# A change to a kernel

A Trainium2 kernel in raw Bass. Each change is traced through the code before it is run; then its result is given, and at the end why.

## The inputs

From the reference program:

~~~python
D_MODEL = 1024
BATCH = 1
SEQ = 512
DEPTH = 1
HEAD_DIM = 64
N_HEADS_NSA = 8
N_KV_NSA = 2
GROUP_NSA = N_HEADS_NSA // N_KV_NSA
N_HEADS_FOX = 8
MIX_WIDTH = (N_HEADS_NSA + N_HEADS_FOX) * HEAD_DIM
NSA_Q_W = N_HEADS_NSA * HEAD_DIM
NSA_KV_W = N_KV_NSA * HEAD_DIM
FOX_W = N_HEADS_FOX * HEAD_DIM
PROJ_SIZES = (NSA_Q_W, NSA_KV_W, NSA_KV_W, NSA_KV_W, NSA_KV_W, NSA_KV_W, NSA_KV_W,
              3 * N_HEADS_NSA, FOX_W, FOX_W, FOX_W, N_HEADS_FOX)
IN_WIDTH = sum(PROJ_SIZES)
D_FF = 2816
D_PLE = 256
ROPE_THETA = 500000.0
ROT_DIM = HEAD_DIM // 4
CMP_BLOCK = 32
CMP_STRIDE = 16
CMP_HIDDEN = 256
SEL_BLOCK = 64
SEL_TOPK = 16
WINDOW = 512
NSA_Q_BLOCK = 32
FOX_Q_BLOCK = 128
FORCED_SCORE = 1e6
EPS = 1e-6
NEG = -1e30
N_META = 16
HGRN_HEADS = 8
HGRN_EXPAND = 128
HGRN_FDIM = HGRN_HEADS * HGRN_EXPAND
HGRN_VDIM = D_MODEL
HGRN_HEAD_V = HGRN_VDIM // HGRN_HEADS
CONV_DIM = D_MODEL
CONV_WIDTH = 3
FFN_CONV_WIDTH = 3
CHUNK = 64
IN_TOTAL = sum(IN_SIZES)
def setup_inputs(seed=0):
    out = dict(first_inputs(seed))
    for name, value in second_inputs(seed + 1).items():
        if name != "x":
            out[name + "_2"] = value
    return out
def setup_inputs(seed=0):
    import zlib
    import numpy as np
    out = dict(_drawn_inputs(seed))
    spreads = {}
    factors = {'q_norm_nsa': 2.757,
     'k_norm_cmp': 3.819,
     'k_norm_slc': 5.796,
     'k_norm_win': 6.628,
     'cmp_pos_k': 8.0,
     'cmp_pos_v': 3.469,
     'ffn2_norm': 3.491,
     'ple_gate_norm': 6.872,
     'ple_norm': 2.844,
     'lb_param_2': 8.0,
     'attn_norm_w_2': 4.246,
     'hgrn_norm_w_2': 61.747,
     'ffn_norm_w_2': 26.692,
     'ffn_conv_b_2': 40.075,
     'final_norm_w_2': 7.79}
    for name, (base, spread) in spreads.items():
        noise = np.random.default_rng([zlib.crc32(name.encode()), seed]).standard_normal(out[name].shape)
        drawn = base * np.exp(spread * noise) if base else spread * noise
        out[name] = jnp.asarray(drawn.astype(out[name].dtype))
    for name, factor in factors.items():
        out[name] = (out[name] * factor).astype(out[name].dtype)
    return out
~~~

## The kernel

This version passes the check below. Parts that the changes do not touch are left out, as marked.

~~~python
from contextlib import ExitStack
import concourse.bass as bass
from concourse import mybir
F32 = mybir.dt.float32
F32R = mybir.dt.float32r
BF16 = mybir.dt.bfloat16
U8 = mybir.dt.uint8
ACT = mybir.ActivationFunctionType
ALU = mybir.AluOpType
AX_X = mybir.AxisListType.X
P = 128
D = 1024
KD = D // P
S = 512
M = 16
T = M + S
TT = S // P
F = 2816
FT = F // P
HD = 64
NH = 8
NKV = 2
# ... lines 23 to 36 left out
U_QA, U_KC, U_VC, U_KS, U_VS, U_KW, U_VW, U_QF, U_KF, U_VF = 0, 4, 5, 6, 7, 8, 9, 10, 14, 18
U_N = 22
# ... lines 39 to 56 left out
ROWS = [
    [("ffn1_norm", 8), ("mix_norm", 8), ("ffn2_norm", 8), ("ple_gate_norm", 8), ("ple_norm", 8),
     ("out_norm_nsa", 4), ("out_norm_fox", 4), ("attn_norm_w_2", 8), ("ffn_norm_w_2", 8),
     ("ffn_conv_b_2", 22), ("hgrn_norm_w_2", 1)],
    [("conv_w_2", 24), ("ffn_conv_w_2", 66), ("lb_param_2", 16)],
    [("cmp_pos_k", 16), ("cmp_pos_v", 16), ("final_norm_w_2", 8)],
]
HEAD_ROWS = ["q_norm_nsa", "k_norm_slc", "k_norm_win", "q_norm_fox", "k_norm_fox", "k_norm_cmp"]
NROWS = [sum(n for _, n in r) for r in ROWS]
NROWS[2] += len(HEAD_ROWS)
def column(name, c=0):
    for t, rows in enumerate(ROWS):
        at = 0
        for n, k in rows:
            if n == name:
                return t, at + c
            at += k
        if t == 2:
            return t, at + HEAD_ROWS.index(name)
    raise KeyError(name)
def raw_count(u):
    return 16 * (u // 2 + 1) + (32 if u >= GATE_UNIT and u % 2 == GATE_UNIT % 2 else 0)
def used_count(u):
    return 1 + 2 * (u + 1) + 6 * sum(u >= w for w in (W_DN1 + 10, W_DN2 + 10, W_PLP, W_DN3 + 10))
CMP, FOX = 2, 3
BRANCHES = (0, 1, FOX)
BLOCKS = (0, 3, 1, 2)
STEPS = [step for n in range(NH) for step in [(n, 0, CMP)] + [(n, i, b) for i in BLOCKS for b in BRANCHES]]
# ... lines 85 to 92 stand in the diff
    return 5 + n % 2
def slot(s):
    n, i, b = STEPS[s]
    return len(BRANCHES) * i + BRANCHES.index(b)
def tile0(first):
    return used_count(first - 1) if first else 1
SMALL = 5
SLOTS = [(lv, g) for lv in range(-1, LEVELS) for g in range(2)]
SLOT_AT = {3 + 7 * k // 5: step for k, step in enumerate(SLOTS)}
SCORES_AT = 31
HALVES = 32
META_LEVELS = range(-1, 4)
def slot_count(lv, g):
    return 2 * (lv + 1) + g + 1
def copy_count(lv, g):
    return 2 * (lv - SMALL) + g + 1
def meta_updates(lv):
    return 1 if lv < 0 else 3 if 2 << lv < M else 1
def level_updates():
    n, ready, decayed, meta = 0, {}, {}, {}
    for lv, g in SLOTS:
        n += 2 if 0 <= lv < LEVELS - 1 else 1
        ready[lv, g] = n
        if 0 <= lv < LEVELS - 1:
            n += 1
            decayed[lv, g] = n
        if g == 0 and lv - 2 in META_LEVELS:
            n += meta_updates(lv - 2)
# ... lines 121 to 131 left out
def build(nc, a, out):
    ctx = ExitStack()
    with ctx:
# ... lines 135 to 141 left out
        def at(name, shape, off, dt=F32):
            return nc.alloc_sbuf_tensor_at(name, shape, dt, offset=base + off)
# ... lines 144 to 149 left out
        XN = area(2 * KD * T * 4)
        xh = at("xh", [P, KD, T], XN, F32R)
        xl = at("xl", [P, KD, T], XN + KD * T * 4, F32R)
# ... lines 153 to 170 left out
        cols = sb("cols", [P, 3, P])
        ones1 = sb("ones1", [P, 1])
        epsc = sb("epsc", [P, 1])
        warm = sb("warm", [P, 4])
        negones = sb("negones", [FL0 + NH, P])
        headsel = sb("headsel", [FL0 + NH, NH])
        forget_b = sb("forget_b", [FL0 + NH, 1])
        rbs = sb("rbs", [P, T])
        std = sb("std", [P, 112])
        rstd = sb("rstd", [P, 112])
        lb = sb("lb", [P, 2, 8])
        lbt = sb("lbt", [P, 4, 8])
        ttm = sb("ttm", [P, 2, VH, 8])
        decay8 = sb("decay8", [P, VH])
        Vm = sb("Vm", [P, 2, P])
        AR = area(2 * FT * S * 4)
        act_h = at("act_h", [P, FT, S], AR, F32R)
        act_l = at("act_l", [P, FT, S], AR + FT * S * 4, F32R)
        x_tok = at("x_tok", [P, TT, D], AR)
        meta_tok = at("meta_tok", [M, D], AR + 16384)
        rows_t = at("rows_t", [P, 3, P], AR + 20480)
        levels_f = at("levels_f", [P, 6, 32], AR + 22528)
        causal_f = at("causal_f", [P, P], AR + 26624)
        cmpneg_f = at("cmpneg_f", [P, TT, 32], AR + 27136)
        uT = at("uT", [P, U_N, S], AR)
        R2 = AR + U_N * S * 4
        w1 = at("w1", [P, 2, 16, CH], R2)
        blk = at("blk", [P, 2, 16, NKV, 32], R2 + 32768)
# ... lines 199 to 205 stand in the diff
        kcsq = at("kcsq", [P, 64], R2 + 42240)
        kcr = at("kcr", [P, 64], R2 + 42496)
        vcmp = at("vcmp", [P, NKV, TT, HD], AR + U_KS * S * 4)
        cstat = sb("cstat", [P, 4, 2 * TT])
        gsig = at("gsig", [P, TT, 24], R2 + 43264)
        w2 = at("w2", [P, 2, 2, HD], R2 + 43776)
        stat = at("stat", [P, 4, 12], R2 + 44800)
        otok = at("otok", [P, TT, D], XN + 4096)
        qs = at("qs", [P, 2, S], AR + U_KC * S * 4, F32R)
        FOX_SLOT = (W_OUT1 + 1) % 2
        kfox = whi[:, FOX_SLOT, :].rearrange("p (e x s) -> p e x s", e=2, x=2)
        qfox = wlo[:, FOX_SLOT, 0:2 * S].rearrange("p (e s) -> p e s", e=2)
# ... lines 218 to 224 stand in the diff
        mixl = at("mixl", [P, KD, T], AR + KD * T * 4, F32R)
        plxh = at("plxh", [P, KD, T], AR + 45056, F32R)
        plxl = at("plxl", [P, KD, T], AR + 45056 + KD * T * 4, F32R)
        out2h = at("out2h", [P, KD, T], AR + 16896, F32R)
        out2l = at("out2l", [P, KD, T], AR, F32R)
        rbsq = at("rbsq", [P, T], TMP + 3 * T * 4)
        gateT = at("gateT", [P, KD, S], AR)
        eT = at("eT", [P, KD, T], XN + KD * T * 4)
        p_tok = at("p_tok", [P, TT, DP], COS)
        p_h = at("p_h", [P, 2, S], COS, F32R)
        p_l = at("p_l", [P, 2, S], XN, F32R)
        LEFT = AR + 71168
        Q = at("Q", [P, VH, T], AR)
        YB = at("YB", [P, KD, T], AR)
        Fg = at("Fg", [P, VH, T], AR + 16896)
        V = at("V", [P, TT + 1, D], AR + 50688)
        GA = at("GA", [P, KD, T], AR + 33792)
        K = at("K", [P, VH, T], AR + 50688)
        A32 = at("A32", [P, VH, TT, 32], AR + 50688 + 16896)
        Ad = at("Ad", [P, VH, S], AR + 73728)
        Am = sb("Am", [M, VH, M])
        Amx = at("Amx", [P, 2, S], COS)
        vmeta = [at("vmeta0", [M, UC], HEADONES), at("vmeta1", [M, UC], LEFT)]
        x_meta = at("x_meta", [P, KD, 48], LEFT + 1024, F32R)
        Tev = at("Tev", [P, 4224], AR + 16896)
        Tod = at("Tod", [P, 4 * T], TMP)
        hs = at("hs", [P, VH, T], XN)
        hsqs = at("hsqs", [P, VH, T], XN + KD * T * 4)
        hgain = at("hgain", [P, KD, S], XN)
        y_tok = at("y_tok", [P, TT, D], AR + 4096)
        assert place["end"] <= SLAB, place["end"]
        ps = ctx.enter_context(nc.psum_tensor("ps", [P, 8, 512], F32))
# ... lines 257 to 326 left out
        v_ready = sem("v_ready")
# ... lines 328 to 339 left out
        score_done = sem("score_done")
# ... lines 341 to 344 left out
        vcmp_ready = sem("vcmp_ready")
        exp_done = sem("exp_done")
        trans_done = sem("trans_done")
        ptev_done = sem("ptev_done")
        pv_done = sem("pv_done")
        o_step = sem("o_step")
        o_done = sem("o_done")
# ... lines 352 to 440 left out
        def _(sp):
# ... lines 442 to 459 left out
            for name in HEAD_ROWS:
                for half in range(2):
                    sp.dma_start(rows_t[r:r + 1, 2, half * HD:(half + 1) * HD], a[name]).then_inc(rows_in, 16)
# ... lines 463 to 465 left out
            def constants_in():
# ... lines 467 to 472 left out
                const(forget_b[FL0:FL0 + NH, :], a["b_forget"].rearrange("a n -> n a"))
# ... lines 474 to 518 left out
            for c0, c1, col0 in ((0, FL0, GA_C), (FL0, FL0 + NH, FL_C), (FL0 + NH, P, 0)):
# ... lines 520 to 554 left out
        def _(pool):
# ... lines 556 to 587 left out
            def k_lo_of(n, half, src, hi_part, lo_part, ready=k_hi, done=k_lo):
                for e in range(2):
                    pool.wait_ge(ready, n + 2)
                    nc.gpsimd.tensor_tensor(lo_part[e * HD:(e + 1) * HD], src, hi_part[half * HD:(half + 1) * HD].bitcast(F32),
                                            ALU.subtract).then_inc(done, 1)
                    pool.wait_ge(done, n + e + 1)
            def q_lo_of(n, q, u, ready, done):
                e = n % 2
                d, other = slice(e * HD, (e + 1) * HD), slice((1 - e) * HD, (2 - e) * HD)
                pool.wait_ge(ready, n + 1)
                nc.gpsimd.tensor_tensor(q[other, e, :], uT[d, u + n // 2, :], q[d, e, :].bitcast(F32), ALU.subtract).then_inc(done, 1)
                pool.wait_ge(done, n + 1)
            def fox_lo_of(n):
                e = n % 2
                q_lo_of(n, qfox, U_QF, fox_q_hi, fox_q_lo)
                if n:
                    pool.wait_ge(fox_k_lo, 2)
                    k_lo_of(2 * n, e, uT[e * HD:(e + 1) * HD, U_KF + n // 2, :], kfox[:, e, 0, :], kfox[:, e, 1, :], fox_k_hi, fox_k_lo)
            def keys_lo(g):
                for n, (b, t, of) in enumerate(NSA_KEYS):
                    if of == g:
                        k_lo_of(2 * n, g, uT[g * HD:(g + 1) * HD, t, :], ksel[:, g, b, 0, :], ksel[:, g, b, 1, :])
            pool.wait_ge(lo_ready, W_OUT1 - 2)
            keys_lo(0)
            lo(W_OUT1 - 2, W_OUT1 % 2)
            pool.wait_ge(lo_ready, W_OUT1 - 1)
            keys_lo(1)
            lo(W_OUT1 - 1, 1 - W_OUT1 % 2)
            pool.wait_ge(lo_ready, W_OUT1)
            for n in range(2):
                q_lo_of(n, qs, U_QA, q_hi, q_lo)
            lo(W_OUT1, W_OUT1 % 2)
            pool.wait_ge(lo_ready, W_OUT1 + 1)
# ... lines 621 to 627 stand in the diff
            nc.gpsimd.memset(A32[:], 0.0).then_inc(a32_zero, 1)
            nc.gpsimd.memset(Ad[:, 0:HG, :], 0.0).then_inc(az, 1)
            lo(W_IN2 + 3, (W_IN2 + 3) % 2)
            nc.gpsimd.memset(Ad[:, HG:VH, :], 0.0).then_inc(az, 1)
            lo_run(W_IN2 + 4, W_END)
        @block.scalar
        def _(act):
            def hi(u, slot, landed, used=None, n=UNIT):
                act.wait_ge(raw_in[slot], landed)
                if used is not None:
                    act.wait_ge(tiles_done, used)
                nc.scalar.activation(whi[:, slot, 0:n], raw[:, slot, 0:n], ACT.Copy).then_inc(hi_ready, 1)
            def hi_at(first, off, i):
                u = first + off
                hi(u + 2 * i, u % 2, raw_count(u) + 16 * i, tile0(first) + 2 * (off - 1) + 4 * i)
            def hi_one(u, n=UNIT):
                if u < W_END:
                    hi(u, u % 2, raw_count(u), used_count(u - 2) if u >= 2 else None, n)
            def square_of(m, n, src, c0, total=3):
                if n > total:
                    act.wait_ge(sq_added, (KD - 1) * m + n - total)
                nc.scalar.activation(tmp[:, n % total if n else total, c0:T], src, ACT.Square).then_inc(sq_ready, 1)
            def root(m, first, at_=0):
                act.wait_ge(ssq_done, m + 1)
                nc.scalar.activation(std[:, at_ + first:at_ + 5], ps[:, SSQ, at_ + first:at_ + 5], ACT.Sqrt, bias=epsc[:, 0:1],
                                     scale=1.0 / D).then_inc(std_ready, 1)
            def rounded(w, n, dst, gain, c0):
                act.wait_ge(h_ready, KD * w + n + 1)
# ... lines 656 to 751 left out
            def head_std(n):
# ... lines 753 to 755 left out
                nc.scalar.activation(tmp[:, 1, 0:S], ps[:, SUM_BANK, :], ACT.Sqrt, bias=epsc[:, 0:1], scale=1.0 / HD).then_inc(ustd, 1)
            def windows(t, kind):
                for par in range(2):
                    for g in range(NKV):
                        s0 = uT[g * HD:(g + 1) * HD, t, par:par + 1]
                        win = bass.AP(tensor=s0.tensor, offset=s0.offset, ap=[s0.ap[0], [2, CB // 2], [CS, NC]])
                        nc.scalar.activation(blk[par * HD:(par + 1) * HD, kind, :, g, 0:NC], win, ACT.Copy).then_inc(blk_cp, 1)
            def keys_hi(g):
                for b, t, of in NSA_KEYS:
                    for e in range(2):
                        if of == g:
                            nc.scalar.activation(ksel[e * HD:(e + 1) * HD, g, b, 0, :], uT[g * HD:(g + 1) * HD, t, :], ACT.Copy).then_inc(k_hi, 1)
            def values(n):
                act.wait_ge(vtr, n + 1)
                nc.scalar.activation(vtok[:, :, n * P:(n + 1) * P], ps[:, turn_bank(n), :].rearrange("p (i d) -> p i d", i=TT),
                                     ACT.Copy).then_inc(v_ready, 1)
            def fox_values(b):
                act.wait_ge(tiles_done, tile0(W_IN1) + 12 + 8 + b + 1)
                for i in range(2 * (b % 2), 2 * (b % 2) + 2):
                    nc.scalar.activation(vtok[:, i, 2 * P + b // 2 * UC:2 * P + (b // 2 + 1) * UC], ps[:, b, i % 2 * UC:(i % 2 + 1) * UC],
                                         ACT.Copy, scale=rstd[:, 1 + i:2 + i]).then_inc(vf_ready, 1)
            def stage_q(n):
                d = slice(n % 2 * HD, (n % 2 + 1) * HD)
                nc.scalar.activation(qs[d, n % 2, :], uT[d, U_QA + n // 2, :], ACT.Copy).then_inc(q_hi, 1)
            def stage_fox_q(n):
                d = slice(n % 2 * HD, (n % 2 + 1) * HD)
# ... lines 782 to 825 left out
            for n in range(2):
                for mt in range(2):
                    c0 = HID0 + HD * (2 * n + mt)
# ... lines 829 to 841 left out
            nc.scalar.activation(kcr[:], ps[:, SMALL_BANK, HID0 + 192:HID0 + 256], ACT.Sqrt, bias=epsc[:, 0:1], scale=1.0 / HD).then_inc(cmp_sq, 1)
            head_std(12)
            head_square_of(13)
            values(0)
            hi_one(W_OUT1)
            head_std(13)
            fox_values(0)
            fox_values(1)
            for n in range(2):
                stage_q(n)
            act.wait_ge(vcmp_zero, 1)
            for i in range(TT):
                r = slice(32 * i, 32 * i + 32)
                nc.scalar.activation(vcmp[r, :, i, :], ps[r, SMALL_BANK, HID0 + 64:HID0 + 192].rearrange("p (g d) -> p g d", g=NKV),
                                     ACT.Copy).then_inc(vcmp_ready, 1)
            nc.scalar.activation(warm[:, 0:1], epsc[:], ACT.Exp).then_inc(warmed, 1)
            values(1)
            fox_values(2)
            act.wait_ge(tiles_done, used_count(W_OUT1 - 1))
            stage_fox_q(0)
            fox_values(3)
            def head_square(n, h0, h1, done):
                i, c0 = BLOCKS[n // 2], n % 2 * S
                k = n + (8 if h0 else 0)
                act.wait_ge(o_done, done)
                if k:
                    act.wait_ge(osq_done, k)
# ... lines 869 to 877 stand in the diff
                if s < NS:
                    n, i, b = STEPS[s]
                    w = (i + 1) * P
                    act.wait_ge(nmax_done, s + 1)
                    if s >= 3:
                        act.wait_ge(trans_done, s - 2)
                        if STEPS[s - 3][2] == CMP:
                            act.wait_ge(csum_done, STEPS[s - 3][0] + 1)
                    if b == CMP:
                        nc.scalar.activation(prob[:, s % 3, 0:P], prob[:, s % 3, 0:P], ACT.Exp).then_inc(exp_done, 1)
                    else:
                        nc.scalar.activation(prob[:, s % 3, 0:w], ps[:, s % 3, 0:w], ACT.Exp, bias=stat[:, 0, slot(s):slot(s) + 1],
                                             accum_out=stat[:, 1, slot(s):slot(s) + 1]).then_inc(exp_done, 1)
                    if s == FOX:
                        stage_fox_q(1)
                    if 1 <= n < NH - 1:
                        if (i, b) == (BLOCKS[1], 0):
                            stage_q(n + 1)
                        if (i, b) == (BLOCKS[1], 1):
                            stage_fox_q(n + 1)
                if s - SQ0 in range(0, 6 * TT, 3):
                    head_square((s - SQ0) // 3, 0, EARLY, PER_HEAD * EARLY)
                if s in LAST_AT:
                    for half in range(2):
                        last_square(2 * LAST_AT.index(s) + half)
                if s >= LAG_T:
# ... lines 904 to 912 stand in the diff
            for n in range(2 * TT - 4, 2 * TT):
                last_square(n)
            act.wait_ge(osq_added, 1)
            nc.scalar.activation(std[:, 0:8], std[:, 8:16], ACT.Sqrt, bias=epsc[:, 0:1], scale=1.0 / S).then_inc(ostd, 1)
            for n in range(KD):
                act.wait_ge(otr, n + 1)
                gain = col("out_norm_nsa", n) if n < 4 else col("out_norm_fox", n - 4)
                nc.scalar.activation(mixh[:, n, M:T], ps[:, 4 + n % 4, :], ACT.Copy, scale=gain).then_inc(xh_ready, 1)
                if n == 3:
                    hi_one(W_OUT1 + 1)
            act.wait_ge(xl_ready, 3 * KD)
            square(W_OUT1, lambda n: pass_on(2, 2, n, xh, "ffn2_norm", M))
            hi_one(W_UP2 + 2)
            root(2, 1)
            hi_one(W_UP2 + 3)
            act.wait_ge(pT_done, 2)
            for e in range(2):
                nc.scalar.activation(p_h[:, e, :], ps[:, 4 + e, :], ACT.Copy).then_inc(ph_ready, 1)
            ffn_up(1, W_UP2, ahead=1, last=False)
            for n in range(KD):
                act.wait_ge(tiles_done, tile0(W_PLP) + n + 1)
                nc.scalar.activation(eT[:, n, M:T], ps[:, E_BANK[n], :], ACT.Copy).then_inc(e_ready, 1)
            hi_one(W_DN2 + 1)
            act.wait_ge(e_ready, KD)
            act.wait_ge(actl_done, 2 * FT)
            for n in range(KD):
                square_of(3, n, eT[:, n, M:T], M)
# ... lines 940 to 1022 left out
            for p in range(1, HALVES + 1):
                if p % 2 == 0:
                    i, j = divmod(p // 2 - 1, 4)
# ... lines 1026 to 1111 left out
        def _(dve):
# ... lines 1113 to 1116 left out
            def add_square(m, n, c0, total=3):
# ... lines 1118 to 1120 left out
                nc.vector.tensor_tensor(tmp[:, total, c0:T], tmp[:, total, c0:T], tmp[:, n % total, c0:T], ALU.add).then_inc(sq_added, 1)
# ... lines 1122 to 1133 left out
            def ffn_up(g, first, conv=False):
                with dve.Fori(0, F // UC) as i:
# ... lines 1136 to 1143 left out
                    if conv:
                        for j in range(2):
# ... lines 1146 to 1151 left out
                            nc.vector.tensor_scalar(y, at_[:, M:T], wc(2), bc, ALU.mult, ALU.add).then_inc(conv_step, 1)
                            dve.wait_ge(conv_step, s0 + 1)
                            nc.vector.scalar_tensor_tensor(y, at_[:, M - 1:T - 1], wc(1), y, ALU.mult, ALU.add).then_inc(conv_step, 1)
                            dve.wait_ge(conv_step, s0 + 2)
                            nc.vector.scalar_tensor_tensor(y, at_[:, M - 2:T - 2], wc(0), y, ALU.mult, ALU.add).then_inc(conv_step, 1)
# ... lines 1157 to 1168 left out
            def ffn_down(first, scale, rest=None):
                for n in range(KD):
                    dve.wait_ge(tiles_done, used_count(first + 9) + n + 1)
                    nc.vector.scalar_tensor_tensor(h[:, n, M:T], ps[:, n, :], scale, h[:, n, M:T],
                                                   ALU.mult, ALU.add).then_inc(h_ready, 1)
# ... lines 1174 to 1194 left out
            for n in ("q_norm_nsa", "q_norm_fox"):
                nc.vector.tensor_scalar(col(n), col(n), HD ** -0.5, None, ALU.mult).then_inc(q_scaled, 1)
# ... lines 1197 to 1203 left out
            nc.vector.tensor_tensor(lbt[:, 2, :], lbt[:, 0, :], lbt[:, 1, :], ALU.add).then_inc(lb_step, 1)
# ... lines 1205 to 1209 left out
            nc.vector.tensor_scalar(lb[:, 1, :], lb[:, 0, :], -1.0, 1.0, ALU.mult, ALU.add).then_inc(p2_free, P2)
# ... lines 1211 to 1215 left out
            def stage_fox_k(n, halves=(0, 1)):
                e = n % 2
                for f in halves:
                    nc.vector.tensor_copy(kfox[f * HD:(f + 1) * HD, e, 0, :],
                                          uT[e * HD:(e + 1) * HD, U_KF + n // 2, :]).then_inc(fox_k_hi, 1)
            def stage_fox_c(n):
                nc.vector.tensor_scalar(negsel[0:FL0 + NH, n % 4, :], negones[:], headsel[:, n:n + 1], None, ALU.mult).then_inc(c_staged, 1)
# ... lines 1223 to 1236 left out
            def rope(n):
                t = ROPED[n]
                if t in NORMED:
                    dve.wait_ge(unorm, NORMED.index(t) + 1)
# ... lines 1241 to 1246 left out
                nc.vector.tensor_tensor(uT[:, t, :], tmp[:, 2, 0:S], tmp[:, 3, 0:S], ALU.add).then_inc(rope_step, 1)
            def positions(n, kind):
# ... lines 1249 to 1251 left out
                for g in range(NKV):
                    nc.vector.tensor_tensor(blk[:, kind, :, g, 0:NC], blk[:, kind, :, g, 0:NC], pos, ALU.add).then_inc(blk_ready, 1)
# ... lines 1254 to 1274 left out
            nc.vector.tensor_tensor(gateT1[:], ps[0:FL0 + NH, 2, :], rbs[0:FL0 + NH, M:T], ALU.mult).then_inc(u_ready, 1)
# ... lines 1276 to 1282 left out
            nc.vector.tensor_scalar(flg[2][:], gateT1[FL0:FL0 + NH, :], forget_b[FL0:FL0 + NH, 0:1], None, ALU.add).then_inc(fl_v, 1)
# ... lines 1284 to 1300 left out
            nc.vector.tensor_tensor_scan(cum[:], ones1[0:8, 0:1].to_broadcast([8, S]), flg[1][:], 0.0,
                                         ALU.mult, ALU.add).then_inc(fl_v, 1)
# ... lines 1303 to 1313 left out
            dve.wait_ge(fl_v, 5)
            nc.vector.tensor_copy(csplit[0:NH, :], cum[:]).then_inc(fl_v, 1)
            dve.wait_ge(fl_v, 6)
            nc.vector.tensor_tensor(csplit[FL0:FL0 + NH, :], cum[:], csplit[0:NH, :].bitcast(F32), ALU.subtract).then_inc(fl_v, 1)
            head_norm(12)
            dve.wait_ge(cmp_sq, 2)
            nc.vector.reciprocal(kcr[:], kcr[:]).then_inc(cmp_step, 1)
            dve.wait_ge(cmp_step, 1)
            nc.vector.scalar_tensor_tensor(kcmp[:], ps[:, SMALL_BANK, HID0:HID0 + 64], col("k_norm_cmp"), kcr[:], ALU.mult, ALU.mult).then_inc(cmp_step, 1)
            head_norm(13)
            dve.wait_ge(vtr, 2)
            nc.vector.tensor_scalar(negsel[:].rearrange("p n q -> p (n q)"), rbs[:, M:T], 0.0, None, ALU.mult).then_inc(fl_v, 1)
            dve.wait_ge(k_lo, 8)
            nc.vector.memset(vcmp[:], 0.0).then_inc(vcmp_zero, 1)
            dve.wait_ge(fl_v, 8)
            for n in range(4):
                stage_fox_c(n)
            dve.wait_ge(gc_ready, TT)
            o_n = [0]
            def weigh(st, c0, c1, g0, gates):
                nc.vector.reciprocal(st[:, 2, c0:c1], st[:, 1, c0:c1]).then_inc(o_step, 1)
                dve.wait_ge(o_step, o_n[0] + 1)
                nc.vector.tensor_tensor(st[:, 3, g0:g0 + gates.shape[-1]], st[:, 2, g0:g0 + gates.shape[-1]], gates, ALU.mult).then_inc(o_step, 1)
                o_n[0] += 2
                dve.wait_ge(o_step, o_n[0])
            dve.wait_ge(tiles_done, used_count(W_OUT1 - 1))
            stage_fox_k(0)
            dve.wait_ge(fox_k_hi, 2)
# ... lines 1342 to 1348 stand in the diff
                    dve.wait_ge(score_done, s + 1)
                    if b == CMP:
                        blocks = lambda x: x.rearrange("p (i k) -> p i k", i=TT)
                        cmax = cstat[:, 0, TT * (n % 2):TT * (n % 2 + 1)]
                        nc.vector.tensor_reduce(cmax, blocks(ps[:, s % 3, 0:P]), AX_X, ALU.max, negate=True).then_inc(cmax_done, 1)
                        dve.wait_ge(cmax_done, n + 1)
                        if s >= 3:
                            dve.wait_ge(trans_done, s - 2)
                        nc.vector.tensor_tensor(blocks(prob[:, s % 3, 0:P]), blocks(ps[:, s % 3, 0:P]),
                                                cmax.unsqueeze(2).to_broadcast([P, TT, 32]), ALU.add).then_inc(nmax_done, 1)
                    else:
                        nc.vector.tensor_reduce(stat[:, 0, slot(s):slot(s) + 1], ps[:, s % 3, 0:w], AX_X, ALU.max,
                                                negate=True).then_inc(nmax_done, 1)
                    if s == FOX:
                        stage_fox_k(1)
                    if 1 <= n < NH - 1:
                        if (i, b) == (BLOCKS[0], FOX) and n + 3 < NH:
                            stage_fox_c(n + 3)
                if 2 <= s < NS + 2 and STEPS[s - 2][2] == CMP:
                    n = STEPS[s - 2][0]
# ... lines 1369 to 1400 stand in the diff
            nc.vector.reciprocal(rstd[:, 0:8], std[:, 0:8]).then_inc(orstd, 1)
            dve.wait_ge(orstd, 1)
            for half in range(2):
                for i in range(TT):
                    nc.vector.tensor_scalar(diag[:, half, i, :], ident[:], rstd[:, 2 * i + half:2 * i + half + 1], None,
                                            ALU.mult).then_inc(diag_made, 1)
            for n in range(KD):
                gain = col("out_norm_nsa", n) if n < 4 else col("out_norm_fox", n - 4)
                dve.wait_ge(xh_ready, 2 * KD + n + 1)
                nc.vector.scalar_tensor_tensor(mixl[:, n, M:T], ps[:, 4 + n % 4, :], gain, mixh[:, n, M:T].bitcast(F32),
                                               ALU.mult, ALU.subtract).then_inc(xl_ready, 1)
            for n in range(KD):
                dve.wait_ge(tiles_done, tile0(W_OUT1) + n + 1)
                nc.vector.tensor_tensor(h[:, n, M:T], h[:, n, M:T], ps[:, n % 4, :], ALU.add).then_inc(h_ready, 1)
                rest_of(3, n, xh, xl, "ffn2_norm", M)
                if n:
                    add_square(2, n, M)
            rsqrt(2, 1)
            keep_spread(2, True)
            ffn_up(1, W_UP2)
            dve.wait_ge(ph_ready, 2)
            dve.wait_ge(tiles_done, tile0(W_UP2) + 2 * 22)
            for e in range(2):
                nc.vector.tensor_tensor(p_l[:, e, :], ps[:, 4 + e, :], p_h[:, e, :].bitcast(F32), ALU.subtract).then_inc(pl_ready, 1)
            for n in range(1, KD):
                add_square(3, n, M)
            ffn_down(W_DN2, 0.5, lambda n: rest_of(4, n, plxh, plxl, "ple_gate_norm", M))
# ... lines 1428 to 1439 left out
            def gate_added(n):
# ... lines 1441 to 1445 left out
                nc.vector.tensor_tensor(h[:, n, M:T], h[:, n, M:T], t, ALU.add).then_inc(h_ready, 1)
# ... lines 1447 to 1468 left out
            with dve.Fori(0, 4) as i:
# ... lines 1470 to 1480 left out
                for j in range(2):
                    dve.wait_ge(sig_done, 4 * i + j + 3)
                    nc.vector.tensor_scalar(Fg[:, bass.ds(2 * i + j, 1), :], tmp[:, 2 + j:3 + j, :], lb[:, 1, bass.ds(2 * i + j, 1)],
                                            lb[:, 0, bass.ds(2 * i + j, 1)], ALU.mult, ALU.add).then_inc(p2_free, 1)
# ... lines 1485 to 1550 left out
            for p in range(1, HALVES + 1):
                if p % 2 == 0:
                    i, j = divmod(p // 2 - 1, 4)
# ... lines 1554 to 1569 left out
            for n in range(2, 4):
                with dve.Fori(0, 4) as i:
# ... lines 1572 to 1579 left out
                    if n == 2:
                        for j in range(2):
                            scaled(t2[j], j, rb4)
                        for j in range(2):
# ... lines 1584 to 1593 left out
                            nc.vector.scalar_tensor_tensor(y1, tmp[:, j:j + 1, C0:T - 1], wc(1), y1, ALU.mult, ALU.add).then_inc(p2_step, 1)
                            dve.wait_ge(p2_step, s0 + 2)
                            y2 = YB[:, bass.ds(2 * i + j, 1), C0 + 2:T]
                            nc.vector.scalar_tensor_tensor(y2, tmp[:, j:j + 1, C0:T - 2], wc(0), y2, ALU.mult, ALU.add).then_inc(p2_free, 2)
# ... lines 1598 to 1613 left out
            for u in range(4):
# ... lines 1615 to 1620 left out
                nc.vector.tensor_tensor(V[0:M, 0, f], ps[0:M, 3 * (u % 2), 0:UC], vmeta[u % 2][:], ALU.add).then_inc(vev, 1)
# ... lines 1622 to 1630 left out
            def head_gated(n):
# ... lines 1632 to 1635 left out
                nc.vector.tensor_tensor(GA[:, n, :], GA[:, n, :], YB[:, n, :], ALU.add).then_inc(normed, 1)
# ... lines 1637 to 1657 left out
            for n in range(KD):
                dve.wait_ge(tiles_done, tile0(W_OUT2) + n + 1)
                nc.vector.tensor_tensor(halves(h[:, n, C0:T]), halves(h[:, n, C0:T]), bank2(n % 4, C0), ALU.add).then_inc(h_ready, 1)
# ... lines 1661 to 1673 left out
        def _(pe):
# ... lines 1675 to 1883 left out
            def turned(n):
                t = ROPED[n]
                if t in NORMED:
                    pe.wait_ge(unorm, NORMED.index(t) + 1)
# ... lines 1888 to 1892 left out
            def hidden(n):
# ... lines 1894 to 1896 left out
                for mt in range(2):
                    c0 = HID0 + HD * (2 * n + mt)
# ... lines 1899 to 1907 left out
            def compressed():
                pe.wait_ge(hid_ready, 4)
                pe.wait_ge(cmp_out_in, 32)
                for e in range(2):
                    for kt in range(2):
                        last = mm(ps[e * HD:(e + 1) * HD, SMALL_BANK, HID0:HID0 + 64], w2[:, 0, kt, :],
# ... lines 1914 to 1951 left out
            fox_tile(0)
            hidden(0)
            turned(4)
            fox_tile(1)
            square_sum(6)
            turned(5)
            gates_turned()
            fox_tile(2)
            square_sum(7)
            turned(6)
            fox_tile(3)
            square_sum(8)
            hidden(1)
            fox_tile(4)
            square_sum(9)
            fox_tile(5)
            fox_tile(6)
            square_sum(10)
            compressed()
            fox_tile(7)
            square_sum(11)
            compressed_sum()
            fox_values(0)
            square_sum(12)
            values(0)
            fox_values(1)
            square_sum(13)
# ... lines 1979 to 1985 stand in the diff
                    w = (i + 1) * P
                    out_ = ps[:, s % 3, 0:w]
                    if s == 0:
                        pe.wait_ge(vf_ready, 6)
                        pe.wait_ge(k_lo, 8)
                        pe.wait_ge(cmp_step, 2)
                        pe.wait_ge(unorm, 4)
                        pe.wait_ge(rope_step, 3 * len(ROPED))
                    if i == 0 and b == 0:
                        pe.wait_ge(q_lo, n + 1)
                    if s == FOX:
                        pe.wait_ge(fl_v, 7)
                    if i == 0 and b == FOX:
                        pe.wait_ge(fox_q_lo, n + 1)
                        pe.wait_ge(fox_k_lo, 2 * (n + 1))
                        pe.wait_ge(c_staged, n + 1)
                    if s >= 3:
                        pe.wait_ge(exp_done, s - 2)
                    q_ = qfox if b == FOX else qs
                    if b == CMP:
                        mm(out_, ident_b[:], cmpneg[:].rearrange("p i k -> p (i k)"), start=True, stop=False, skip_group_check=True)
                        d = slice(e * HD, (e + 1) * HD)
                        for t in range(TT):
                            for c in range(0, P, 32):
                                last = mm(ps[c:c + 32, s % 3, 32 * t:32 * t + 32], uT[d, U_QA + n // 2, t * P + c:t * P + c + 32],
                                          kcmp[d, 32 * it:32 * it + 32], start=False, stop=True, skip_group_check=True)
                    else:
                        mm(ps[:, s % 3, w - P:w], ident_b[:], causal[:], start=True, stop=False, skip_group_check=True)
                        keys = [kfox[:, e, x, 0:w] if b == FOX else ksel[:, it, b, x, 0:w] for x in range(2)]
                        if b == FOX:
                            mm(out_, negsel[:, n % 4, :], csplit[:, 0:w], start=False, stop=False, skip_group_check=True)
                        for x in range(2):
                            last = mm(out_, q_[:, e, i * P:(i + 1) * P], keys[x], start=False, stop=(x == 1), skip_group_check=True)
                    last.then_inc(score_done, 1)
                if LAG_T <= s < NS + LAG_T:
                    q = s - LAG_T
# ... lines 2022 to 2053 stand in the diff
                for i in range(TT):
                    pe.wait_ge(diag_made, n // 4 * TT + i + 1)
                    last = mm(ps[:, 4 + n % 4, i * P:(i + 1) * P], otok[:, i, n * P:(n + 1) * P], diag[:, n // 4, i, :],
                              start=True, stop=True)
                last.then_inc(otr, 1)
            def out_products(n, k):
                return products(n % 4, n % 2, (W_OUT1 + n // 2) % 2, (mixh, mixl), WHOLE, 1, k)
            for n in range(4):
                turned_out(n)
            pe.wait_ge(lo_ready, W_OUT1 + 1)
            for k in range(KD):
                pe.wait_ge(xl_ready, 2 * KD + k + 1)
                for n in range(2):
                    last = out_products(n, k)
                    if k == KD - 1:
                        last.then_inc(tiles_done, 1)
                if k < 4:
                    turned_out(4 + k)
            for n in range(2, KD):
                if n % 2 == 0:
                    pe.wait_ge(lo_ready, W_OUT1 + n // 2 + 1)
                if n >= 4:
                    pe.wait_ge(h_ready, 2 * KD + n - 3)
                for k in range(KD):
                    last = out_products(n, k)
                last.then_inc(tiles_done, 1)
            opening(W_UP2, W_UP2 % 2, 3, after_square(2), lambda: norm_sums(2, True), lambda: norm_spread(2, True))
            pe.wait_ge(p_in, 16)
# ... lines 2082 to 2186 left out
            for p in range(1, HALVES + 1):
                t, half = divmod(p - 1, 2)
                i, j = divmod(t, 4)
# ... lines 2190 to 2317 left out
def constants():
# ... lines 2319 to 2323 left out
    out["k_headones"] = (r[:, None] // HD == r[None, :] // HD).astype(f)
    rot_dim = HD // 4
# ... lines 2326 to 2330 left out
    for b in range(0, P, HD):
# ... lines 2332 to 2342 left out
    out["k_headsel"] = np.concatenate([np.eye(NH, dtype=f), np.zeros((FL0 - NH, NH), f), np.eye(NH, dtype=f)])
# ... lines 2344 to 2365 left out
~~~

## The check

Each version is built for the chip and then run in the instruction-level simulator with its race detector on. The run must end, and the outputs must be finite and agree with the reference within bounds. A version can fail by a data race, a semaphore race, a deadlock, NaN or inf, wrong values, a read of memory that it has not written, or a refusal by the build. The simulator fills memory that was never written with NaN and refuses most reads of bytes that still belong to an earlier tile.

## Change 1, to the kernel above

~~~diff
--- before.py
+++ after.py
@@ -85,8 +85,23 @@
 PER_HEAD = 1 + len(BRANCHES) * TT
 NS = len(STEPS)
 NSA_KEYS = [(b, t, g) for g in range(NKV) for b, t in enumerate((U_KS, U_KW))]
-LAG_T, LAG_V, LAG_O = 2, 4, 5
+LAG_T = 2
+GROUPS = NH * TT
+SLOTS_T = 6
 GATE_OF = (2, 0, 1)
+def group(s):
+    n, r = divmod(s, PER_HEAD)
+    return TT * n + max(r - 1, 0) // len(BRANCHES)
+FIRST = [s for s in range(NS) if s == 0 or group(s) != group(s - 1)] + [NS, NS + 2]
+VALUES_AT = {FIRST[g + 2]: g for g in range(GROUPS)}
+def values_at(q):
+    return FIRST[group(q) + 2]
+def out_at(s):
+    return [q for q in range(NS) if values_at(q) + max(1, 4 + q - FIRST[group(q) + 1] if group(q) < GROUPS - 1 else 4 + q - NS) == s]
+LAST_OUT = values_at(NS - 1) + len(BRANCHES)
+def out_column(s):
+    n, i, b = STEPS[s]
+    return len(BRANCHES) * HD if b == CMP else HD * BRANCHES.index(b)
 def taken(t):
     return t + 1 if t < U_QF else t + 2
 def turn_bank(n):
@@ -199,7 +214,7 @@
         vtok = at("vtok", [P, TT, 768], R2)
         ksel = at("ksel", [P, NKV, 2, 2, S], R2 + 12288, F32R)
         prob = at("prob", [P, 3, S], R2 + 28672)
-        probT = at("probT", [P, 3, TT, P], R2 + 34816)
+        probT = at("probT", [P, SLOTS_T, TT, P], XN + 20480)
         diag = at("diag", [P, 2, TT, P], R2 + 28672)
         hid = at("hid", [P, 2, 2, NKV, 32], R2 + 40960)
         kcmp = at("kcmp", [P, 64], R2 + 41984)
@@ -218,7 +233,7 @@
         negsel = at("negsel", [P, 4, P], AR + U_VW * S * 4, F32R)
         csplit = at("csplit", [P, S], AR + U_VS * S * 4, F32R)
         cum = at("cum", [NH, S], R2 + 38912)
-        osq = at("osq", [P, S], XN + 28672)
+        osq = at("osq", [P, S], XN)
         flg = [at("flg_ln", [NH, S], R2 + 30720), at("flg_log", [NH, S], R2 + 36864), at("flg_in", [NH, S], R2 + 28672)]
         gateT1 = at("gateT1", [FL0 + NH, S], R2 + 40960)
         mixh = at("mixh", [P, KD, T], AR, F32R)
@@ -621,7 +636,7 @@
             for n in range(2):
                 fox_lo_of(n)
             for n in range(2, NH):
-                pool.wait_ge(o_done, PER_HEAD * (n - 1) + 2)
+                pool.wait_ge(score_done, PER_HEAD * (n - 1) + 5)
                 q_lo_of(n, qs, U_QA, q_hi, q_lo)
                 fox_lo_of(n)
             lo_run(W_OUT1 + 1, W_IN2 + 3)
@@ -869,9 +884,9 @@
                 nc.scalar.activation(osq[:, 0:(h1 - h0) * HD], otok[:, i, c0 + h0 * HD:c0 + h1 * HD], ACT.Square,
                                      accum_out=rstd[:, k - n + 2 * i + n % 2:k - n + 2 * i + n % 2 + 1]).then_inc(osq_done, 1)
             EARLY = NH - 3
-            SQ0 = PER_HEAD * EARLY + LAG_O + 1
+            SQ0 = PER_HEAD * EARLY + 11
             LAST0 = PER_HEAD * (NH - 1)
-            LAST_AT = [LAST0 + LAG_O + 1 + TT, LAST0 + LAG_O + 3 + TT]
+            LAST_AT = [NS - 1, NS + 1]
             def last_square(n):
                 head_square(n, EARLY, NH, LAST0 + 1 + (n // 2 + 1) * len(BRANCHES))
             for s in range(NS + LAG_T):
@@ -904,9 +919,9 @@
                     q = s - LAG_T
                     n, i, b = STEPS[q]
                     act.wait_ge(trans_done, q + 1)
-                    if q >= 3:
-                        act.wait_ge(pv_done, q - 2)
-                    nc.scalar.activation(probT[:, q % 3, 0:i + 1, :],
+                    if q >= SLOTS_T:
+                        act.wait_ge(pv_done, q - SLOTS_T + 1)
+                    nc.scalar.activation(probT[:, q % SLOTS_T, 0:i + 1, :],
                                          ps[:, 3 + q % 3, 0:(i + 1) * P].rearrange("p (k q) -> p k q", k=i + 1),
                                          ACT.Copy).then_inc(ptev_done, 1)
             nc.scalar.activation(warm[:, 1:2], epsc[:], ACT.Sqrt).then_inc(warmed, 1)
@@ -1342,7 +1357,7 @@
             for f in range(2):
                 nc.vector.tensor_tensor(kfox[f * HD:(f + 1) * HD, 0, 1, :], uT[0:HD, U_KF, :], kfox[0:HD, 0, 0, :].bitcast(F32),
                                         ALU.subtract).then_inc(fox_k_lo, 1)
-            for s in range(NS + LAG_O):
+            for s in range(LAST_OUT + 1):
                 if s < NS:
                     n, i, b = STEPS[s]
                     w = (i + 1) * P
@@ -1369,32 +1384,31 @@
                     dve.wait_ge(exp_done, s - 1)
                     nc.vector.tensor_reduce(cstat[:, 1, TT * (n % 2):TT * (n % 2 + 1)], blocks(prob[:, (s - 2) % 3, 0:P]), AX_X,
                                             ALU.add).then_inc(csum_done, 1)
-                if s >= LAG_O:
-                    q = s - LAG_O
+                if 1 <= s // PER_HEAD < NH - 1 and s % PER_HEAD == 9:
+                    stage_fox_k(s // PER_HEAD + 1)
+                for q in out_at(s):
                     n, i, b = STEPS[q]
+                    ob, oc = 6 + group(q) % 2, out_column(q)
                     if b == CMP:
                         c = TT * (n % 2)
                         dve.wait_ge(csum_done, n + 1)
                         weigh(cstat, c, c + TT, c, gsig[:, :, 3 * n + GATE_OF[0]])
-                        dve.wait_ge(pv_done, q + 1)
-                        nc.vector.tensor_tensor(otok[:, :, HD * n:HD * (n + 1)], ps[:, 6 + q % 2, 0:TT * HD].rearrange("p (i d) -> p i d", i=TT),
+                        dve.wait_ge(pv_done, FIRST[group(q) + 1])
+                        nc.vector.tensor_tensor(otok[:, :, HD * n:HD * (n + 1)], ps[:, ob, oc:oc + TT * HD].rearrange("p (i d) -> p i d", i=TT),
                                                 cstat[:, 3, c:c + TT].unsqueeze(2).to_broadcast([P, TT, HD]), ALU.mult).then_inc(o_done, 1)
                         continue
                     c = slot(q)
                     if b == 0:
                         dve.wait_ge(exp_done, q + 3)
                         weigh(stat, c, c + 3, c, gsig[:, i, 3 * n:3 * n + 2])
-                    dve.wait_ge(pv_done, q + 1)
+                    dve.wait_ge(pv_done, FIRST[group(q) + 1])
                     c0 = (S if b == FOX else 0) + HD * n
                     o = otok[:, i, c0:c0 + HD]
                     if b == FOX:
-                        nc.vector.tensor_scalar(o, ps[:, 6 + q % 2, 0:HD], stat[:, 2, c:c + 1], None,
-                                                ALU.mult).then_inc(o_done, 1)
+                        nc.vector.tensor_scalar(o, ps[:, ob, oc:oc + HD], stat[:, 2, c:c + 1], None, ALU.mult).then_inc(o_done, 1)
                     else:
                         dve.wait_ge(o_done, q)
-                        nc.vector.scalar_tensor_tensor(o, ps[:, 6 + q % 2, 0:HD], stat[:, 3, c:c + 1], o, ALU.mult, ALU.add).then_inc(o_done, 1)
-                    if 1 <= s // PER_HEAD < NH - 1 and (i, b) == (BLOCKS[1], 0):
-                        stage_fox_k(s // PER_HEAD + 1)
+                        nc.vector.scalar_tensor_tensor(o, ps[:, ob, oc:oc + HD], stat[:, 3, c:c + 1], o, ALU.mult, ALU.add).then_inc(o_done, 1)
             dve.wait_ge(osq_done, 16)
             nc.vector.tensor_tensor(std[:, 8:16], rstd[:, 0:8], rstd[:, 8:16], ALU.add).then_inc(osq_added, 1)
             dve.wait_ge(ostd, 1)
@@ -1979,7 +1993,7 @@
             values(1)
             fox_values(2)
             fox_values(3)
-            for s in range(NS + LAG_V):
+            for s in range(FIRST[-1] + 1):
                 if s < NS:
                     n, i, b = STEPS[s]
                     e, it = n % 2, n // 4
@@ -2022,32 +2036,33 @@
                     n, i, b = STEPS[q]
                     if s == LAG_T:
                         pe.wait_ge(vf_ready, 8)
-                    if s == LAG_V:
-                        pe.wait_ge(v_ready, 2)
                     pe.wait_ge(exp_done, q + 1)
                     if q >= 3:
                         pe.wait_ge(ptev_done, q - 2)
                     for k in range(i + 1):
                         last = nc.tensor.transpose(ps[:, 3 + q % 3, k * P:(k + 1) * P], prob[:, q % 3, k * P:(k + 1) * P], ident[:])
                     last.then_inc(trans_done, 1)
-                if s >= LAG_V:
-                    q = s - LAG_V
-                    n, i, b = STEPS[q]
-                    pe.wait_ge(ptev_done, q + 1)
-                    if q >= 2:
-                        pe.wait_ge(o_done, q - 1)
-                    if b == CMP:
-                        if n == 0:
-                            pe.wait_ge(vcmp_ready, TT)
-                        last = mm(ps[:, 6 + q % 2, 0:TT * HD], probT[:, q % 3, 0, :], vcmp[:, n // 4].rearrange("p i d -> p (i d)"),
-                                  start=True, stop=True)
-                    else:
-                        v0 = 2 * P + HD * n if b == FOX else b * P + HD * (n // 4)
-                        for k in range(i + 1):
-                            for c in range(0, P, 32):
-                                last = mm(ps[c:c + 32, 6 + q % 2, 0:HD], probT[:, q % 3, k, c:c + 32], vtok[:, k, v0:v0 + HD],
-                                          start=(k == 0), stop=(k == i))
-                    last.then_inc(pv_done, 1)
+                if s in VALUES_AT:
+                    g = VALUES_AT[s]
+                    if g == 0:
+                        pe.wait_ge(v_ready, 2)
+                        pe.wait_ge(vcmp_ready, TT)
+                    if g >= 2:
+                        pe.wait_ge(o_done, FIRST[g - 1])
+                    for q in range(FIRST[g], min(FIRST[g + 1], NS)):
+                        n, i, b = STEPS[q]
+                        ob, oc = 6 + g % 2, out_column(q)
+                        pe.wait_ge(ptev_done, q + 1)
+                        if b == CMP:
+                            last = mm(ps[:, ob, oc:oc + TT * HD], probT[:, q % SLOTS_T, 0, :], vcmp[:, n // 4].rearrange("p i d -> p (i d)"),
+                                      start=True, stop=True)
+                        else:
+                            v0 = 2 * P + HD * n if b == FOX else b * P + HD * (n // 4)
+                            for k in range(i + 1):
+                                for c in range(0, P, 32):
+                                    last = mm(ps[c:c + 32, ob, oc:oc + HD], probT[:, q % SLOTS_T, k, c:c + 32], vtok[:, k, v0:v0 + HD],
+                                              start=(k == 0), stop=(k == i))
+                        last.then_inc(pv_done, 1)
             def turned_out(n):
                 if n >= 4:
                     pe.wait_ge(xl_ready, 2 * KD + n - 3)
~~~

### Trace

1. The hunks in order.
 - Header: LAG_V and LAG_O go; GROUPS = 32, SLOTS_T = 6, `group`, FIRST, VALUES_AT, `out_at`, LAST_OUT, `out_column` come.
 - `probT`: 3 slots at R2+34816 become 6 at XN+20480. `osq`: XN+28672 becomes XN.
 - Pool: the gate for heads 2 to 7 changes from `o_done` to `score_done`.
 - ACT: SQ0, LAST_AT, and the `probT` slot with its `pv_done` wait.
 - DVE: loop length, `stage_fox_k` moved, outputs by `out_at(s)`, banks 6 + group % 2 with a column.
 - PE: loop length, value products issued by group, `o_done` waited per group.

2. Tables. PER_HEAD = 13, NS = 104. `group` gives r = 0..3 to the first group of a head, then 4..6, 7..9, 10..12. FIRST = 0, 4, 7, 10, 13, 17, 20, 23, 26, 30, ..., 91, 95, 98, 101, 104, 106, which is 34 entries. VALUES_AT: 7→0, 10→1, 13→2, 17→3, ..., 98→28, 101→29, 104→30, 106→31. All keys are distinct and PE runs s = 0..106, so every group is issued.

3. `out_at`. For g = 31, FIRST[32] is NS, so both arms agree. Group 0: offsets max(1,0), 1, 2, 3, so q = 0, 1 come at s = 8, q = 2 at 9, q = 3 at 10. Group 1: 11, 12, 13. Group 3: 18, 19, 20. Group 4: 21, 21, 22, 23. Group 30: 105, 106, 107. Group 31: 107, 108, 109. At s = 107 the list is [100, 101], ascending. DVE runs to LAST_OUT = 109. Each q appears once and in order, so `dve.wait_ge(o_done, q)` stays exact.

4. PSUM columns. Branches 0, 1, FOX take columns 0, 64, 128; CMP takes 192..447. The bank has 512 fp32, so nothing overlaps. Does a later `start=True` spoil an earlier result in the bank? The Trainium skill's PSUM page says `first_mm` clears bits, not data. Each step's accumulation is finished before the next step's opens, and inside a step the four `c` groups lie in different quadrants. No partial sum is open when bits are cleared elsewhere in its quadrant.

5. Can DVE read a bank that PE is writing? DVE waits `pv_done, FIRST[group(q) + 1]`, the whole group. PE then moves to the other bank; group g waits `o_done, FIRST[g - 1]`, the count after group g-2. For g = 2 that is 4 outputs (q = 0..3); for g = 31 it is 98 (q ≤ 97, group 29). Bank × quadrant exclusion therefore holds for both engines. First use: g = 0 waits `v_ready` 2 and `vcmp_ready` 4 before bank 6, and bank 7 comes later still. The removed PE waits were `v_ready`, per-step `o_done` and `vcmp_ready`; each has its replacement.

6. `probT` slots. ptev q writes q % 6 after `pv_done >= q - 5`, so step q-6 has been read. q = 6 waits for 1, and q = 103 waits for 98. PE reads q after `ptev_done, q + 1`. A group spans at most 4 steps. Does this close a cycle? ACT at iteration s = q+2 needs the product of step s-8. The distance from step to issue is 7 for q = 0 and for q = 10, 6 for 4 and 7, so it is issued at PE iteration s-1 or earlier. That PE iteration v needs ptev only up to FIRST[g+1]-1 ≤ v-3, even in the tail (g = 31: 103 against v = 106), and those were evacuated at earlier ACT iterations. PE iteration v also needs `exp_done` v-1, already past on ACT. No cycle there.

7. The wait on `o_done` at g: group g-2 finishes at DVE iteration FIRST[g]+3 at most, which needs score_done FIRST[g]+4. PE has issued score FIRST[g+2] by then. Tail: g = 30 at s = 104 wants 95, q = 94 comes at DVE 101; g = 31 wants 98, q = 97 comes at DVE 104, whose products were issued at PE 101. Satisfiable.

8. Bytes. XN spans 2*8*528*4 = 33792. `osq` takes 0..2047, `otok` 4096..20479, `probT` 6*4*128*4 = 12288 bytes, 20480..32767. The three are disjoint and inside. The old occupants are xh and xl (xl begins at 16896). Could ACT write `probT` while the projection still reads xl? `fox_values(3)` precedes the loop on PE, and ptev 0 follows `trans_done` 1; the TensorE page states matmuls complete in program order. The `osq` writes begin at s = 76, behind `o_done` 65. Later xl writes by `rest_of(3, ...)` follow DVE's own wait for `pv_done` 104; xh at XN is rewritten by ACT after `osq_added`, which follows `osq_done` 16. Whether a left-out line puts something else live in XN is not visible.

9. Squares on ACT. SQ0 = 76, steps 76, 79, ..., 97, needing `o_done` 65; q = 64 is in group 19, values at FIRST[21] = 69, output at 72. LAST_AT = 103, 105. At 103 it wants 95: q = 94 comes at DVE 101, from products at PE 98. At 105 it wants 98: q = 97 at DVE 104, from products at PE 101. Neither needs the ptev that ACT has yet to do (101, 103). After the loop, 101 and 104 remain and ptev 103 is already issued. `head_square` order keeps `osq_done` at k = 8 onward.

10. Pool gate. Head n waits `score_done` 13(n-1)+5, so all scores of head n-2, the last readers of qs and qfox slot e, are complete. n = 2: 18 ≥ 13. `ready` n+1 still orders it behind ACT's `stage_q` at r = 4, which itself follows that score. PE needs q_lo only at 13n+1, after the gate's score. The fox k low part is ordered through `fox_k_hi`.

11. `stage_fox_k` moved. Old place: s = 13m + 9 after output 13m+4. New: the same s, before the outputs. Its WAR is against head m-1's scores, covered by `score_done` s+1 waited just above. Heads 2..7 are staged once each; 2m+... counts keep their order.

12. Statistics held longer. `stat` has 12 slots per head. The latest `weigh` is q = 10 at s = 18, a lag of 8, and the same slot's next exp needs nmax at DVE iteration q+13. `stat` rows 2 and 3 are read by q+2 at s = 20, before the next `weigh` at 31. `cstat` alternates by head parity; CMP head n is used at 13n+8. `exp_done, q + 3` is far past at every output.

13. Names. LAG_V and LAG_O have no remaining use in printed lines; left-out lines cannot be judged. All matmul operands keep their shapes and partition starts, only free offsets change.

14. Weighing. No printed line gives a race, cycle or overlap. The riskiest new access is ACT's write of `probT` over xl, closed by `act.wait_ge(trans_done, q + 1)`; next the shared bank per group, closed by `dve.wait_ge(pv_done, FIRST[group(q) + 1])` together with `pe.wait_ge(o_done, FIRST[g - 1])`. The remaining doubt is an unseen tenant of XN. The forecast is that the version passes.

Verdict before the run: it passes the check (chance of passing: 88 in 100).

### Result

The version passed the check. It also gave the right result on a Trainium2 chip.

## Why change 1 passed

A near version failed with a data race:

~~~text
PsumBankConflict: PSUM bank conflict (core 0): DVE READ(ps) and the earlier PE WRITE(ps) both use PSUM bank 6, partitions 0-31, and nothing orders them: the earlier instruction is PE instruction #4041 and engine DVE is only synchronized with PE instructions through #4028.
Prior Instruction I-8795 :  PE Matmult out=[dt.float32@ps_set+3200:[[4096, 32], [1, 64]]] in=[dt.float32@vtok_92_set+1472:[[3072, 128], [1, 64]], dt.float32@probT_95_set+2176:[[3072, 128], [1, 32]]] start_tensor_calc=False stop_tensor_calc=True tile_size=(128, 32) tile_position=(0, 0) 
[cut]
~~~

From that version to this one:

~~~diff
--- before.py
+++ after.py
@@ -1394,5 +1394,5 @@
                         dve.wait_ge(csum_done, n + 1)
                         weigh(cstat, c, c + TT, c, gsig[:, :, 3 * n + GATE_OF[0]])
-                        dve.wait_ge(pv_done, q + 1)
+                        dve.wait_ge(pv_done, FIRST[group(q) + 1])
                         nc.vector.tensor_tensor(otok[:, :, HD * n:HD * (n + 1)], ps[:, ob, oc:oc + TT * HD].rearrange("p (i d) -> p i d", i=TT),
                                                 cstat[:, 3, c:c + TT].unsqueeze(2).to_broadcast([P, TT, HD]), ALU.mult).then_inc(o_done, 1)
@@ -1402,5 +1402,5 @@
                         dve.wait_ge(exp_done, q + 3)
                         weigh(stat, c, c + 3, c, gsig[:, i, 3 * n:3 * n + 2])
-                    dve.wait_ge(pv_done, q + 1)
+                    dve.wait_ge(pv_done, FIRST[group(q) + 1])
                     c0 = (S if b == FOX else 0) + HD * n
                     o = otok[:, i, c0:c0 + HD]
~~~

The easiest place to break was sharing one PSUM bank among a whole group. PE now writes up to four steps into bank `6 + g % 2`. DVE may read only when no write to that bank is pending.

`dve.wait_ge(pv_done, FIRST[group(q) + 1])` waits for the group's last product. `pe.wait_ge(o_done, FIRST[g - 1])` keeps PE out of a bank until group g-2 is read.

The near version waited `pv_done, q + 1`. Its message fits q = 100:
- `ps` +3200 is bank 6, column 128 (FOX).
- `vtok` +1472 is k = 1, n = 7.
- `probT` +2176 is slot 4, k = 1.

Group 30 is steps 98, 99 and 100. Step 99 issues 8 matmuls, and four more of step 100 precede its first k = 1 matmul. That matmul is therefore 13 after the last one of step 98, matching #4041 against #4028. DVE was likely reading q = 98 after `pv_done` 99, which is 101 in the passing version.

The columns are disjoint, but the message and the Trainium skill's PSUM page both apply the rule per bank and quadrant. Before the change, bank `6 + q % 2` held one step, so `q + 1` was enough.

The trace in hindsight. Step 5 decided it: it quoted the DVE wait for the whole group and counted the opposite PE wait, 4 for g = 2 and 98 for g = 31. Steps 6, 7 and 9 recount correctly, including the tail values 95 and 98. Steps 8 and 13 left open unseen tenants of XN and unseen uses of the removed LAG names; the build and simulator pass settle these for the checker, and the chip run gave the right result.

To carry over. When results of several steps are packed into one PSUM bank, check that the reader waits for the last write to that bank and the next writer waits for the last read. Disjoint columns do not separate two engines in the same bank and quadrant.
